# A change to a kernel

A Trainium2 kernel in raw Bass. Each change is traced through the code before it is run; then its result is given, and at the end why.

## The inputs

From the reference program:

~~~python
D_MODEL = 1024
BATCH = 1
SEQ = 512
DEPTH = 1
DEC_BATCH = 8
DEC_SEQ = 8
PAST_LEN = 4096
PAGE_SIZE = 128
H_R = 4
DK_R = 128
DV_R = 256
QK_R = H_R * DK_R
V_R = H_R * DV_R
H_M = 4
DH_M = 256
W_M = H_M * DH_M
CONV_W = 4
N_KEYS = 128
N_EXPERTS = N_KEYS * N_KEYS
P_HEADS = 8
P_DKEY = 256
P_HALF = P_DKEY // 2
P_TOPK = 16
P_BLOCK = 256
CHUNK = 128
ROPE_BASE = 10000.0
EPS = 1e-6
IN_SIZES = (QK_R, QK_R, V_R, V_R, W_M, W_M, W_M, H_M, H_M, D_MODEL, D_MODEL)
IN_WIDTH = 2 * QK_R + 2 * V_R + 3 * W_M + 2 * H_M + 2 * D_MODEL
kernel_name = 'hybrid_retention_mlstm_peer_step'
_drawn_inputs = setup_inputs
def setup_inputs(seed: int = 0) -> dict:
    key = jax.random.key(seed)
    ks = jax.random.split(key, 32)
    f32 = jnp.float32
    def nrm(k, shape, scale):
        return jax.random.normal(k, shape, f32) * scale
    def gain(k, shape):
        return 1.0 + 0.01 * jax.random.normal(k, shape, f32)
    return {
        'x_prompt': nrm(ks[0], (BATCH, SEQ, D_MODEL), 1.0),
        'x_sample': nrm(ks[1], (DEC_BATCH, DEC_SEQ, D_MODEL), 1.0),
        'state_ret': nrm(ks[2], (DEPTH, DEC_BATCH, H_R, DK_R, DV_R), 2.0),
        'state_mlstm_C': nrm(ks[3], (DEPTH, DEC_BATCH, H_M, DH_M, DH_M), 0.5),
        'state_mlstm_n': nrm(ks[4], (DEPTH, DEC_BATCH, H_M, DH_M), 0.5),
        'state_mlstm_m': nrm(ks[5], (DEPTH, DEC_BATCH, H_M), 1.0),
        'state_conv': nrm(ks[6], (DEPTH, DEC_BATCH, CONV_W - 1, W_M), 1.0),
        'norm1_g': gain(ks[7], (DEPTH, D_MODEL)),
        'w_in': nrm(ks[8], (DEPTH, D_MODEL, IN_WIDTH), D_MODEL ** -0.5),
        'b_i': nrm(ks[9], (DEPTH, H_M), 0.1),
        'b_f': 3.0 + nrm(ks[10], (DEPTH, H_M), 0.5),
        'conv_w': nrm(ks[11], (DEPTH, CONV_W, W_M), 0.5),
        'conv_b': nrm(ks[12], (DEPTH, W_M), 0.02),
        'w_mq': nrm(ks[13], (DEPTH, H_M, DH_M, DH_M), DH_M ** -0.5),
        'w_mk': nrm(ks[14], (DEPTH, H_M, DH_M, DH_M), DH_M ** -0.5),
        'ret_norm_g': gain(ks[15], (DEPTH, H_R, DV_R)),
        'mlstm_norm_g': gain(ks[16], (DEPTH, H_M, DH_M)),
        'w_br': nrm(ks[17], (DEPTH, V_R, D_MODEL), V_R ** -0.5),
        'w_bm': nrm(ks[18], (DEPTH, W_M, D_MODEL), W_M ** -0.5),
        'w_out': nrm(ks[19], (DEPTH, D_MODEL, D_MODEL), D_MODEL ** -0.5),
        'norm2_g': gain(ks[20], (DEPTH, D_MODEL)),
        'w_pq': nrm(ks[21], (DEPTH, D_MODEL, P_HEADS * P_DKEY), D_MODEL ** -0.5),
        'sub_keys1': nrm(ks[22], (DEPTH, N_KEYS, P_HALF), P_HALF ** -0.5),
        'sub_keys2': nrm(ks[23], (DEPTH, N_KEYS, P_HALF), P_HALF ** -0.5),
        'expert_u': nrm(ks[24], (DEPTH, N_EXPERTS, D_MODEL), D_MODEL ** -0.5),
        'expert_v': nrm(ks[25], (DEPTH, N_EXPERTS, D_MODEL), P_HEADS ** -0.5),
        'norm_f_g': gain(ks[26], (D_MODEL,)),
    }
def setup_inputs(seed=0):
    import zlib
    import numpy as np
    out = dict(_drawn_inputs(seed))
    spreads = {}
    factors = {'ret_norm_g': 25.065, 'mlstm_norm_g': 28.388, 'norm2_g': 12.685, 'norm_f_g': 31.276}
    for name, (base, spread) in spreads.items():
        noise = np.random.default_rng([zlib.crc32(name.encode()), seed]).standard_normal(out[name].shape)
        drawn = base * np.exp(spread * noise) if base else spread * noise
        out[name] = __import__('jax').numpy.asarray(drawn.astype(out[name].dtype))
    for name, factor in factors.items():
        out[name] = (out[name] * factor).astype(out[name].dtype)
    return out
~~~

## The kernel

This version passes the check below. Parts that the changes do not touch are left out, as marked.

~~~python
import math
import numpy as np
import concourse.bass as bass
from concourse import mybir
from contextlib import ExitStack
F32 = mybir.dt.float32
F32R = mybir.dt.float32r
U32 = mybir.dt.uint32
ACT = mybir.ActivationFunctionType
ALU = mybir.AluOpType
AX = mybir.AxisListType.X
P = 128
D = 1024
KD = D // P
SEQ = 512
NB = 8
TS = 8
NS = NB * TS
NCH = SEQ // P
NT = NCH + 1
TOK = SEQ + NS
HALF_TOK = TOK // 2
PAST = 4096
H = 4
DK = 128
DV = 256
DH = 256
CW = 4
QK_R = H * DK
V_R = H * DV
PH = 8
NKEY = 128
TOPK = 16
# ... lines 34 to 38 left out
GRP = 512
C_QKVG = 0
C_XM = 2 * QK_R + 2 * V_R
C_VM = C_XM + D
C_IF = C_XM + 3 * D
C_GR = C_IF + 2 * H
C_GM = C_GR + D
# ... lines 46 to 48 left out
FIRST, LAST = (0, 1), (2, 3, 4)
FIRST_TOK = len(FIRST) * P
LAST_TOK = TOK - FIRST_TOK
def _log_gamma():
    return np.log1p(-np.exp2(-5.0 - np.arange(H, dtype=np.float32))).astype(np.float32)
def _tables():
    t = {}
    lg = _log_gamma()
    half = DK // 2
# ... lines 58 to 66 left out
    scale = np.float32(DK ** -0.5)
# ... lines 68 to 97 left out
    where, at, parts = {}, 0, []
    for k, v in t.items():
        v = np.ascontiguousarray(v, dtype=np.float32)
        where[k] = (at, v.shape[1])
        at += v.shape[1]
# ... lines 103 to 105 left out
NTAB = _TABLES.shape[1]
COLS = ["norm1_g", "norm2_g", "ret_norm_g", "mlstm_norm_g", "conv_b", "conv_w0", "conv_w1", "conv_w2", "conv_w3"]
class Arena:
    def __init__(self, tensor, words):
        self.tensor, self.words, self.top = tensor, words, 0
        self.upper, self.upper_words = None, 0
    def set_upper(self, tensor, words):
        self.upper, self.upper_words = tensor, words
    def take(self, *shape, at=None):
        n = int(np.prod(shape))
        if at is None and self.top < self.words < self.top + n:
            self.top = self.words
        a = self.top if at is None else at
        if at is None:
            self.top += n
        if a < self.words:
            assert a + n <= self.words, (a, n, self.words)
            v = self.tensor[:, a:a + n]
        else:
            a -= self.words
            assert a + n <= self.upper_words, (a, n, self.upper_words)
            v = self.upper[:, a:a + n]
        if len(shape) == 1:
            return v
        names = "abcd"[:len(shape)]
        return v.rearrange("p (" + " ".join(names) + ") -> p " + " ".join(names),
                           **{k: s for k, s in zip(names[1:], shape[1:])})
class Chain:
    def __init__(self, eng, sem):
        self.eng, self.sem, self.n = eng, sem, 0
    def then(self, ins):
        self.n += 1
        ins.then_inc(self.sem, 1)
        self.eng.wait_ge(self.sem, self.n)
def rows(c):
    return P if c < NCH else NS
def bc(ap, *shape):
    return ap.unsqueeze(len(shape) - 1).to_broadcast(list(shape))
def mid(ap, n, *shape):
    return ap.unsqueeze(1).to_broadcast(list(shape))
class SplitProducts:
    UK = 2
    U = KD // UK
    def __init__(self, sem, prefix, xs, ws, wf, nf, products, short=None):
        self.short = short
        self.xs, self.ws, self.wf, self.nf, self.products = xs, ws, wf, nf, products
        self.arrived = [sem(f"{prefix}_w_arrived{i}") for i in range(nf)]
        self.hi, self.lo, self.steps = sem(prefix + "_split_hi"), sem(prefix + "_split_lo"), sem(prefix + "_steps")
    def start(self, g):
        if isinstance(self.products, int):
            if self.short and isinstance(g, int) and g > self.short:
                return self.short * (self.U - 1 + self.products) + (g - self.short) * (self.U - 1 + len(FIRST))
            return g * (self.U - 1 + self.products)
        return g * (self.U - 1) + sum(self.products[0:g])
    def unit_done(self, g, u):
        return self.start(g) + u + 1 if u < self.U - 1 else self.start(g + 1)
    def product_done(self, g, j):
        return self.start(g) + self.U - 1 + j + 1
    def load(self, sp, g, u, first, weight):
        if not first or u >= self.nf:
            sp.wait_ge(self.lo, self.U * g + (u + 1 - self.nf))
        sp.dma_start(self.wf[:, u % self.nf], weight[:, u * self.UK:(u + 1) * self.UK, :]).then_inc(self.arrived[u % self.nf], 16)
    def split_hi(self, act, g, u, first, x=None):
        act.wait_ge(self.arrived[u % self.nf], 16 * ((self.U // self.nf) * g + (u // self.nf + 1)))
# ... lines 170 to 173 left out
        k = slice(u * self.UK, (u + 1) * self.UK)
        if x is not None:
            act.activation(self.xs[:, 0, k, :], x[:, k, :], ACT.Copy)
        act.activation(self.ws[:, u % 2, 0], self.wf[:, u % self.nf], ACT.Copy).then_inc(self.hi, 1)
    def split_lo(self, dve, g, u, x=None):
        dve.wait_ge(self.hi, self.U * g + (u + 1))
        k = slice(u * self.UK, (u + 1) * self.UK)
        if x is not None:
            dve.tensor_tensor(self.xs[:, 1, k, :], x[:, k, :], self.xs[:, 0, k, :].bitcast(F32), ALU.subtract)
        dve.tensor_tensor(self.ws[:, u % 2, 1], self.wf[:, u % self.nf], self.ws[:, u % 2, 0].bitcast(F32),
                          ALU.subtract).then_inc(self.lo, 1)
    def multiply(self, pe, g, bank, token_major, free, tiles=NT):
        passes = ((0, 0), (0, 1), (1, 0))
        for u in range(self.U):
            pe.wait_ge(self.lo, self.U * g + (u + 1))
            for j in range(tiles if token_major else GRP // P):
                if u == 0:
                    free(j)
                for kk in range(self.UK):
                    k = u * self.UK + kk
                    for xp, wp in passes:
                        flags = dict(start=k == 0 and xp + wp == 0, stop=k == KD - 1 and xp == 1)
                        w = self.ws[:, u % 2, wp, kk]
                        if token_major:
                            ins = pe.matmul(bank[j][0:rows(j), :], self.xs[:, xp, k, j * P:j * P + rows(j)], w, **flags)
                        else:
                            for half in range(2):
                                ins = pe.matmul(bank[2 * j + half][:, 0:HALF_TOK], w[:, j * P:(j + 1) * P],
                                                self.xs[:, xp, k, half * HALF_TOK:(half + 1) * HALF_TOK], **flags)
# ... lines 203 to 206 left out
def program(nc, I, O):
    with ExitStack() as ctx:
        LOWER = NTAB + len(COLS) * KD + 4 * KD * TOK + NT * H * (DH + 1) + NT * D + NT * 2 * H
        UPPER = 53200 - LOWER
        SPLIT = 2 * KD * TOK + 2 * 2 * SplitProducts.UK * GRP
        A = Arena(ctx.enter_context(nc.sbuf_tensor("lower", [P, LOWER], F32)), LOWER)
        bank = [ctx.enter_context(nc.psum_tensor(f"bank{i}", [P, GRP], F32)) for i in range(8)]
        tab = A.take(NTAB)
        T = {k: tab[:, a:a + n] for k, (a, n) in _WHERE.items()}
# ... lines 216 to 218 left out
        yrT = A.take(KD, TOK)
        BASE = A.top
        held = []
        def sem(name):
            held.append(nc.alloc_semaphore(name=name))
            return held[-1]
# ... lines 225 to 230 left out
        env = dict(nc=nc, I=I, O=O, A=A, bank=bank, T=T, tab=tab, cols=cols, col=col, xnT=xnT, yrT=yrT, sem=sem)
        def plain_upper(stack, name):
            A.set_upper(stack.enter_context(nc.sbuf_tensor(name, [P, UPPER], F32)), UPPER)
        def split_upper(stack, name):
            A.set_upper(stack.enter_context(nc.sbuf_tensor(name, [P, UPPER - SPLIT], F32)), UPPER - SPLIT)
            xs = stack.enter_context(nc.sbuf_tensor(name + "_x_split", [P, 2 * KD * TOK], F32R))
            ws = stack.enter_context(nc.sbuf_tensor(name + "_w_split", [P, 2 * 2 * SplitProducts.UK * GRP], F32R))
            env["xs"] = xs[:, :].rearrange("p (s k t) -> p s k t", s=2, k=KD)
            env["ws"] = ws[:, :].rearrange("p (r s k c) -> p r s k c", r=2, s=2, k=SplitProducts.UK)
        def split_part(stack, name, tokens, uk):
            x_words, w_words = 2 * KD * tokens, 2 * 2 * uk * GRP
            A.set_upper(stack.enter_context(nc.sbuf_tensor(name, [P, UPPER - x_words - w_words], F32)), UPPER - x_words - w_words)
            xs = stack.enter_context(nc.sbuf_tensor(name + "_x_split", [P, x_words], F32R))
            ws = stack.enter_context(nc.sbuf_tensor(name + "_w_split", [P, w_words], F32R))
            env["xs"] = xs[:, :].rearrange("p (s k t) -> p s k t", s=2, k=KD)
            env["ws"] = ws[:, :].rearrange("p (r s k c) -> p r s k c", r=2, s=2, k=uk)
        proj = A.take(NT, 2 * QK_R + 2 * V_R)
        PROJ_END = A.top
        with ExitStack() as upper:
            split_upper(upper, "upper1")
            norm_and_retention_projection(env, proj)
        A.top = PROJ_END
        with ExitStack() as upper:
            plain_upper(upper, "upper2")
            retention(env, proj)
        A.top = BASE
        v = A.take(NT, H, DH + 1)
        o = A.take(NT, D)
        kT = A.take(KD, TOK)
        qT = A.take(KD, TOK)
        gates = A.take(NT, 2 * H)
        assert A.top == LOWER
        with ExitStack() as upper:
            split_upper(upper, "upper3")
            mlstm_projection(env, v, o, kT, qT, gates)
        A.top = LOWER
# ... lines 267 to 271 left out
        hmT = qT
        A.top = BASE
        x1 = A.take(NT, D)
        xn2 = A.take(NT, D)
        at_kT, at_qT = BASE + NT * H * (DH + 1) + NT * D, BASE + NT * H * (DH + 1) + NT * D + KD * TOK
        at_xnT, at_yrT = BASE - 2 * KD * TOK, BASE - KD * TOK
        keys = A.take(2, NKEY, at=3 * D)
        flat = lambda t: t.rearrange("p c d -> p (c d)")[:, 0:KD * LAST_TOK].rearrange("p (k t) -> p k t", k=KD)
        yr_last, hm_last = flat(x1[:, len(FIRST):, :]), flat(xn2[:, len(FIRST):, :])
        A.top = LOWER
        with ExitStack() as upper:
            words = split_part(upper, "upper5", FIRST_TOK, 2)
            env["xn2T"] = A.take(KD, FIRST_TOK, at=at_kT)
            env["junk"] = A.take(D, at=at_kT + KD * FIRST_TOK)
            retire()
            early = (A.take(Merge.NF, 1, GRP, at=0), [sem(f"p6m_w_arrived{i}") for i in range(Merge.NF)])
            merge_first(env, hmT, x1, xn2, keys, yr_last, hm_last, early)
            release()
        A.top = LOWER
        with ExitStack() as upper:
            split_part(upper, "upper6", LAST_TOK, 1)
            homes = [None, at_kT + KD * LAST_TOK, at_qT, at_qT + 2 * D, at_yrT, at_yrT + 2 * D, at_xnT, at_xnT + 2 * D]
            env["junk"] = A.take(D, at=2 * D)
            env["kT_low"] = A.take(KD, LAST_TOK, at=at_kT)
            experts(env, x1, xn2, keys, yr_last, hm_last, homes, early)
def transpose_tile(pe, src, ident, banks, n, last_sem, before=None):
# ... lines 298 to 306 left out
def norm_and_retention_projection(env, proj):
    nc, I, A, T, bank, sem = (env[k] for k in ("nc", "I", "A", "T", "bank", "sem"))
    xnT, col = env["xnT"], env["col"]
    NF = 4
    wf = A.take(NF, SplitProducts.UK, GRP)
    ms = A.take(NT, 1)
    x, junk = proj[:, :, 0:D], proj[:, 0, D:2 * D]
    NG = proj.shape[2] // GRP
    i0 = _WHERE["ident"][0]
    NALL = (2 * QK_R + V_R) // GRP
    split = SplitProducts(sem, "p1", env["xs"], env["ws"], wf, NF, NT, NALL)
    U = split.U
# ... lines 319 to 322 left out
    w_in = I["w_in"].rearrange("(k p) c -> p k c", p=P)
    with nc.Block() as block:
        @block.sync
        def _(sp):
            for c in range(NCH):
                sp.dma_start(x[:, c, :], I["x_prompt"][c * P:(c + 1) * P, :]).then_inc(loaded[c], 16)
                if c == 0:
                    sp.dma_start(T["ident"], I["tables"][:, i0:i0 + P]).then_inc(ident, 16)
                    sp.dma_start(env["cols"].rearrange("p a b -> p (a b)"), I["cols"]).then_inc(ident, 16)
            sp.dma_start(x[0:NS, NCH, :], I["x_sample"]).then_inc(loaded[NCH], 16)
            for u in range(U):
                split.load(sp, 0, u, True, w_in[:, :, 0:GRP])
            sp.dma_start(env["tab"][:, 0:i0], I["tables"][:, 0:i0]).then_inc(tables, 16)
            sp.dma_start(env["tab"][:, i0 + P:], I["tables"][:, i0 + P:]).then_inc(tables, 16)
            with sp.Fori(1, NG) as g:
                for u in range(U):
                    split.load(sp, g, u, False, w_in[:, :, bass.ds(g * GRP, GRP)])
            sp.wait_ge(tables, 32)
        @block.scalar
        def _(act):
            for c in range(NT):
# ... lines 344 to 349 left out
                act.activation(ms[0:n, c, :], ms[0:n, c, :], ACT.Sqrt, bias=EPS, scale=1.0 / D).then_inc(roots, 1)
            def copy_out(g):
                for c in range(len(FIRST) if isinstance(g, int) and g >= NALL else NT):
                    n = rows(c)
                    act.wait_ge(split.steps, split.product_done(g, c))
                    act.activation(proj[0:n, c, bass.ds(g * GRP, GRP)], bank[c][0:n, :], ACT.Copy).then_inc(copied, 1)
            act.wait_ge(kept, 2 * NT)
            for u in range(U):
                split.split_hi(act, 0, u, True, xnT)
            with act.Fori(1, NALL) as g:
                split.split_hi(act, g, 0, False)
                copy_out(g - 1)
                for u in range(1, U):
                    split.split_hi(act, g, u, False)
            for g in range(NALL, NG):
                split.split_hi(act, g, 0, False)
                copy_out(g - 1)
                for u in range(1, U):
                    split.split_hi(act, g, u, False)
            copy_out(NG - 1)
        @block.vector
        def _(dve):
# ... lines 372 to 389 left out
            for u in range(U):
                split.split_lo(dve, 0, u, xnT)
            with dve.Fori(1, NG) as g:
                for u in range(U):
                    split.split_lo(dve, g, u)
        @block.tensor
        def _(pe):
# ... lines 397 to 402 left out
                transpose_tile(pe, x[:, c, :], T["ident"], bank[6:8], rows(c), turned, free)
            split.multiply(pe, 0, bank, True, lambda c: None)
            with pe.Fori(1, NALL) as g:
                split.multiply(pe, g, bank, True, lambda c: pe.wait_ge(copied, NT * (g - 1) + (c + 1)))
            for g in range(NALL, NG):
                before = NT * (NALL - 1) if g == NALL else NT * NALL + len(FIRST) * (g - 1 - NALL)
                split.multiply(pe, g, bank, True, lambda c: pe.wait_ge(copied, before + c + 1), len(FIRST))
def retention(env, proj):
    nc, I, O, A, T, bank, sem = (env[k] for k in ("nc", "I", "O", "A", "T", "bank", "sem"))
    yrT, col = env["yrT"], env["col"]
    rr = A.take(2, 2 * H, DK)
    part = A.take(4, 2 * H, DK // 2)
    qT, kT, qdT = A.take(H, P), A.take(H, P), A.take(H, P)
    kd = A.take(H, DK)
    prob = A.take(H, P)
    S = A.take(H, DV)
    y = A.take(2, H, DV)
    stats, mv, rstd = A.take(H, 6), A.take(H, 2), A.take(H)
    SS = A.take(H, NB, DV)
    qz = A.take(H, NB, NS)
    kz = A.take(H, NB, DK)
    gamma = np.exp(_log_gamma())
    cdec = [float(np.exp(_log_gamma()[h] * L)) for L in (P, TS) for h in range(H)]
    states, silu = sem("p2_states"), sem("p2_silu")
    own, pool_own, rotated = sem("p2_own"), sem("p2_pool_own"), sem("p2_rotated")
# ... lines 428 to 434 left out
    def rotate(eng, chain, c):
        n = rows(c)
        k_ = "s" if c == NCH else "p"
        qk = proj[0:n, c, 0:2 * QK_R].rearrange("p (h two d) -> p h two d", two=2, d=DK // 2)
        cs = T["rope"].rearrange("p (t two d) -> p t two d", t=NT, two=2)[0:n, c]
        for i, (x, f) in enumerate(((0, 0), (1, 1), (0, 1), (1, 0))):
            ins = eng.tensor_tensor(part[0:n, i], qk[:, :, x, :],
                                    mid(cs[:, f, :], 2 * H, n, 2 * H, DK // 2), ALU.mult)
# ... lines 443 to 445 left out
        eng.tensor_tensor(rr[0:n, c % 2, :, 0:DK // 2], part[0:n, 0], part[0:n, 1], ALU.subtract)
        eng.tensor_tensor(rr[0:n, c % 2, :, DK // 2:], part[0:n, 2], part[0:n, 3], ALU.add).then_inc(rotated, 1)
        eng.wait_ge(rotated, c + 1)
        if c:
            eng.wait_ge(kv, c)
        eng.tensor_tensor(kd[0:n], rr[0:n, c % 2, H:2 * H], bc(T["ret_kdec_" + k_][0:n], n, H, DK), ALU.mult).then_inc(kd_out, 1)
    with nc.Block() as block:
        @block.sync
        def _(sp):
            for h in range(H):
                sp.dma_start(SS[:, h], I["state_ret"].rearrange("b h k v -> h k b v")[h]).then_inc(states, 16)
            sp.wait_ge(new_state, NCH * H)
            sp.dma_start(O["ret_p"].rearrange("h k v -> k h v"), S).then_inc(stored, 16)
            for h in range(H):
                sp.wait_ge(new_state, NCH * H + NB * (h + 1))
                sp.dma_start(O["ret_s"].rearrange("b h k v -> h k b v")[h], SS[:, h]).then_inc(stored, 16)
            sp.wait_ge(stored, 16 * (H + 1))
        @block.scalar
        def _(act):
            for c in FIRST:
                n = rows(c)
# ... lines 467 to 491 left out
        def _(pool):
            chain = Chain(pool, pool_own)
            pool.wait_ge(rotated, 1)
# ... lines 495 to 498 left out
        def _(dve):
            chain = Chain(dve, own)
            def mask_k(c):
                n = rows(c)
                if c == NCH:
                    dve.wait_ge(kd_out, c + 1)
                    for h in range(H):
                        dve.tensor_tensor(kz[0:n, h], mid(kd[0:n, h, :], NB, n, NB, DK),
                                          bc(T["batch_rows"][0:n], n, NB, DK), ALU.mult).then_inc(masked, 1)
# ... lines 508 to 542 left out
            def head_norm(c):
                n = rows(c)
                yc = y[0:n, c % 2]
                dve.wait_ge(y_out, 2 * (c + 1))
                for h in range(H):
                    ins = dve.bn_stats(stats[0:n, h], yc[:, h])
                chain.then(ins)
                for h in range(H):
                    ins = dve.bn_aggr(mv[0:n, h], stats[0:n, h])
                ins.then_inc(var, 1)
                dve.wait_ge(root, c + 1)
                chain.then(dve.reciprocal(rstd[0:n, :], rstd[0:n, :]))
                for h in range(H):
                    ins = dve.tensor_scalar(yc[:, h], yc[:, h], mv[0:n, h, 0:1], rstd[0:n, h:h + 1], ALU.subtract, ALU.mult)
                if c in LAST:
                    ins.then_inc(yn, 1)
                    return
                chain.then(ins)
                dve.wait_ge(silu, len(FIRST))
                yr = yc.rearrange("p h v -> p (h v)")
                dve.tensor_tensor(yr, yr, proj[0:n, c, 2 * QK_R + V_R:], ALU.mult).then_inc(yn, 1)
            def keep_y(c):
                n = rows(c)
                for half in range(2):
                    dve.wait_ge(yturned, 2 * c + half + 1)
                    k = 4 * half
                    dve.tensor_tensor(yrT[:, k:k + 4, c * P:c * P + n], quarter(bank[7], n),
                                      bc(col["ret_norm_g"][:, k:k + 4], P, 4, n), ALU.mult).then_inc(ykept, 1)
            rotate(dve, chain, 0)
            weigh(0)
            for c in range(NCH):
                new_states(c)
                weigh(c + 1)
                if c:
                    keep_y(c - 1)
                head_norm(c)
            mask_k(NCH)
            keep_y(NCH - 1)
            new_states(NCH)
            head_norm(NCH)
            keep_y(NCH)
        @block.tensor
        def _(pe):
            def scores_of(c):
                n = rows(c)
                pe.wait_ge(rotated, c + 1)
                for side in range(2):
                    if c:
                        pe.wait_ge((q_out, k_out)[side], c)
                    for h in range(H):
                        ins = pe.transpose(bank[side][:, h * P:h * P + n], rr[0:n, c % 2, side * H + h, :], T["ident"][0:n, 0:n])
# ... lines 594 to 660 left out
            state_products(NCH)
            turn_y(NCH)
def token_tiles_of(half):
    if half == 0:
        return [(0, HALF_TOK, False)]
    return [(HALF_TOK, SEQ - HALF_TOK, False), (SEQ, NS, True)]
def mlstm_projection(env, v, o, kT, qT, gates):
    nc, I, O, A, T, bank, sem = (env[k] for k in ("nc", "I", "O", "A", "T", "bank", "sem"))
    xnT, col = env["xnT"], env["col"]
    PAD = CW - 1
    xm = kT.rearrange("p k t -> p (k t)")[:, 0:KD * (PAD + SEQ)].rearrange("p (k t) -> p k t", k=KD)
    xs = A.take(KD, NB * (PAD + TS)).rearrange("p k (b t) -> p k b t", b=NB)
    xcT = qT
    NF = 2
    wf = A.take(NF, SplitProducts.UK, GRP)
    wqk = A.take(2, KD, DH)
    wif = A.take(KD, 2 * H)
    bias = A.take(2 * H)
    past = A.take(D, at=0)
    tails = A.take(KD, (NB + 1) * PAD)
    tail_rows = past
    NTAIL = (NB + 1) * PAD
    past_read, small, wqk_in = sem("p3_past_read"), sem("p3_small"), sem("p3_wqk")
    past_turned, past_in, cleared = sem("p3_past_turned"), sem("p3_past_in"), sem("p3_cleared")
    xm_copied, copied = sem("p3_xm_copied"), sem("p3_copied")
    if_done, if_kept = sem("p3_if_done"), sem("p3_if_kept")
    own, conv, act_out = sem("p3_own"), sem("p3_conv"), sem("p3_silu")
    tail_in, tail_turned, tail_out = sem("p3_tail_in"), sem("p3_tail_turned"), sem("p3_tail_out")
    products_qk, q_kept, k_kept, stored = (sem("p3_" + n) for n in ("products_qk", "q_kept", "k_kept", "stored"))
    w_in = I["w_in"].rearrange("(k p) c -> p k c", p=P)
    NG = 3 * D // GRP
    XG = D // GRP
    NB4 = GRP // P
    split = SplitProducts(sem, "p3", env["xs"], env["ws"], wf, NF, [NB4] * XG + [NT] * XG + [len(FIRST)] * XG)
    U = split.U
    def copies(g):
        return sum(split.products[XG:g])
    EH = DH // P
    def weight(g):
        return w_in[:, :, C_XM + g * GRP:C_XM + (g + 1) * GRP]
    with nc.Block() as block:
        @block.sync
        def _(sp):
            sp.dma_start(past[0:NB * PAD, :], I["state_conv"]).then_inc(past_read, 16)
            for g in range(NG):
                for u in range(U):
                    split.load(sp, g, u, g == 0, weight(g))
                if g == 0:
                    sp.dma_start(wif, w_in[:, :, C_IF:C_IF + 2 * H]).then_inc(small, 16)
                    sp.dma_start(bias, I["bias"].broadcast_to([P, 2 * H])).then_inc(small, 16)
                    sp.dma_start(wqk[:, 0], I["w_mq"].rearrange("h (k p) e -> p (h k) e", p=P)).then_inc(wqk_in, 16)
                    sp.dma_start(wqk[:, 1], I["w_mk"].rearrange("h (k p) e -> p (h k) e", p=P)).then_inc(wqk_in, 16)
            sp.wait_ge(tail_out, 2)
            sp.dma_start(O["conv_p"], tail_rows[0:PAD, :]).then_inc(stored, 16)
            sp.dma_start(O["conv_s"], tail_rows[PAD:NTAIL, :]).then_inc(stored, 16)
            sp.wait_ge(stored, 32)
        @block.scalar
        def _(act):
            act.wait_ge(cleared, 1)
            def copy_xm(g):
                for b in range(NB4):
                    j = g * NB4 + b
                    act.wait_ge(split.steps, split.product_done(g, b))
                    for half in range(2):
                        for t0, m, sample in token_tiles_of(half):
                            src = bank[2 * b + half][:, t0 - half * HALF_TOK:t0 - half * HALF_TOK + m]
                            if sample:
                                act.activation(xs[:, j, :, PAD:], src.rearrange("p (b t) -> p b t", b=NB), ACT.Copy).then_inc(xm_copied, 1)
                            else:
                                act.activation(xm[:, j, PAD + t0:PAD + t0 + m], src, ACT.Copy)
            def copy_out(g):
                for c in range(split.products[g]):
                    n = rows(c)
                    act.wait_ge(split.steps, split.product_done(g, c))
                    if g < 2 * XG:
                        h = 2 * (g - XG)
                        act.activation(v[0:n, c, h:h + 2, 0:DH], bank[c][0:n, :].rearrange("p (h e) -> p h e", h=2),
                                       ACT.Copy).then_inc(copied, 1)
                    else:
                        act.activation(o[0:n, c, (g - 2 * XG) * GRP:(g - 2 * XG + 1) * GRP], bank[c][0:n, :], ACT.Sigmoid).then_inc(copied, 1)
            for g in range(NG):
                for u in range(U):
                    split.split_hi(act, g, u, g == 0, xnT if g == 0 else None)
                    if u == 0 and g:
                        (copy_xm if g <= XG else copy_out)(g - 1)
# ... lines 746 to 756 left out
        def _(dve):
# ... lines 758 to 760 left out
            dve.memset(xm[:, :, 0:PAD], 0.0).then_inc(cleared, 1)
            dve.wait_ge(past_turned, 1)
            dve.tensor_copy(xs[:, :, :, 0:PAD],
                            bank[5][:, 0:KD * NB * PAD].rearrange("p (k b t) -> p k b t", k=KD, b=NB)).then_inc(past_in, 1)
            dve.wait_ge(past_in, 1)
            dve.wait_ge(cleared, 1)
            def convolve(j):
# ... lines 768 to 770 left out
                for i in range(CW):
                    w = col[f"conv_w{i}"][:, j:j + 1]
                    for out, src in ((out_p, xm[:, j, i:i + SEQ]), (out_s, xs[:, j, :, i:i + TS])):
# ... lines 774 to 777 left out
                    if j == KD - 1 and i == CW - 1:
# ... lines 779 to 781 left out
            for g in range(NG):
                for u in range(U):
                    split.split_lo(dve, g, u, xnT if g == 0 else None)
                    if XG <= g < 2 * XG and u % 2:
                        for b in range(2):
                            convolve((g - XG) * NB4 + 2 * (u // 2) + b)
                if g == 2 * XG - 1:
                    tv = tails.rearrange("p k (b t) -> p k b t", t=PAD)
                    dve.tensor_copy(tv[:, :, 0, :], xm[:, :, SEQ:SEQ + PAD])
                    dve.tensor_copy(tv[:, :, 1:, :], xs[:, :, :, TS:TS + PAD]).then_inc(tail_in, 1)
# ... lines 792 to 795 left out
            for half in range(2):
                dve.wait_ge(tail_turned, half + 1)
                dve.tensor_copy(tail_rows[0:NTAIL, half * GRP:(half + 1) * GRP], bank[5 + half][0:NTAIL, :]).then_inc(tail_out, 1)
# ... lines 799 to 804 left out
        def _(pe):
            pe.wait_ge(past_read, 16)
            n = NB * PAD
            for k in range(KD):
                ins = pe.transpose(bank[5][:, k * n:(k + 1) * n], past[0:n, k * P:(k + 1) * P], T["ident"][0:n, 0:n])
            ins.then_inc(past_turned, 1)
            pe.wait_ge(past_in, 1)
            for g in range(NG):
                def free(j, g=g):
                    if 1 <= g < XG:
                        pe.wait_ge(xm_copied, NB4 * (g - 1) + j + 1)
                    elif g == XG:
                        pe.wait_ge(xm_copied, NB4 * (g - 1) + j // 2 + 1)
                    elif g > XG:
                        pe.wait_ge(copied, copies(g - 1) + j + 1)
                split.multiply(pe, g, bank, g >= XG, free, split.products[g])
                if g == XG:
                    pe.wait_ge(xm_copied, KD)
                    pe.wait_ge(small, 32)
# ... lines 824 to 835 left out
            pe.wait_ge(wqk_in, 32)
# ... lines 837 to 852 left out
def mlstm(env, v, o, kT, qT, gates):
    nc, I, O, A, T, bank, sem = (env[k] for k in ("nc", "I", "O", "A", "T", "bank", "sem"))
# ... lines 855 to 879 left out
    S = {x: sem("p4_" + x) for x in names}
# ... lines 881 to 891 left out
    with nc.Block() as block:
# ... lines 893 to 897 left out
        def _(sp):
            def load(h):
                for e in range(2):
                    sp.dma_start(Cs[:, h % 2, :, e, 0:DH], C_dram[h][:, :, e, :]).then_inc(S[f"loads{h % 2}"], 16)
            sp.dma_start(n_rows[0:NB * H, :], I["state_n"]).then_inc(S["small"], 16)
            for s in range(NB):
                sp.dma_start(m_prev[s * TS:(s + 1) * TS, 1, :], I["state_m"][s:s + 1, :].broadcast_to([TS, H])).then_inc(S["small"], 16)
            load(0)
            load(1)
            for h in range(H):
                for part in range(2):
                    sp.wait_ge(S["Cs_new"], 2 * NB * h + NB * (part + 1))
# ... lines 910 to 972 left out
        def _(dve):
# ... lines 974 to 985 left out
            dve.wait_ge(S["small"], 16 * (NB + 1))
# ... lines 987 to 1179 left out
        def _(pe):
# ... lines 1181 to 1186 left out
            pe.wait_ge(S["small"], 16 * (NB + 1))
# ... lines 1188 to 1324 left out
class Merge:
    XG = D // GRP
    NB4 = GRP // P
    NF = 4
    def __init__(self, env, name, tiles, uk, sets, turn_banks, xn, yr, hm, branch, x1, xn2, g_row, lead=None, query=None, early=None):
        I, A, sem = env["I"], env["A"], env["sem"]
        self.tiles, self.UK, self.U, self.turn_banks = tiles, uk, KD // uk, turn_banks
        self.sets, self.operands, self.branch, self.merged, self.query = sets, (xn, yr, hm), branch, branch[0], query
        self.lead, self.lead_query, self.lead_free = lead if lead else (None, None, None)
        QG = 2 * PH // self.NB4
        self.L = QG if lead else 0
        self.late = 2 * self.XG if lead else 0
        self.base = self.L + self.late
        self.GATES, self.BRANCHES, self.QUERIES = (self.base + self.XG * i for i in (2, 4, 5))
        self.NG = self.QUERIES + (QG if query else 0)
        self.x1, self.xn2, self.g_row, self.xn2T, self.junk = x1, xn2, g_row, env["xn2T"], env["junk"]
        self.xs, self.ws, self.ident = env["xs"], env["ws"], env["T"]["ident"]
        self.wf = early[0] if early else A.take(self.NF, uk, GRP)
        self.early = early
        self.ms = A.take(NT, 1)
        self.m = len(tiles)
        self.n = sum(rows(c) for c in tiles)
        def blocks_of(weight):
            return weight.rearrange("(k p) c -> p k c", p=P)
        w_in = blocks_of(I["w_in"])
        whole = [w_in[:, :, C_GR:C_GR + D], w_in[:, :, C_GM:C_GM + D], blocks_of(I["w_br"]), blocks_of(I["w_bm"]), blocks_of(I["w_out"])]
        w_pq = blocks_of(I["w_pq"])
        queries = [w_pq[:, :, j * GRP:(j + 1) * GRP] for j in range(QG)]
        own_gates = [w_in[:, :, C_QKVG + 2 * QK_R + V_R:C_XM], w_in[:, :, C_XM + 2 * D:C_IF]]
        self.weights = queries[0:self.L]
        self.weights += [own_gates[i // self.XG][:, :, (i % self.XG) * GRP:(i % self.XG + 1) * GRP] for i in range(self.late)]
        self.weights += [whole[g // self.XG][:, :, (g % self.XG) * GRP:(g % self.XG + 1) * GRP] for g in range(5 * self.XG)]
        self.weights += queries[0:self.NG - self.QUERIES]
        self.opened, self.applied = sem(name + "_opened"), sem(name + "_applied")
        self.arrived = early[1] if early else [sem(f"{name}_w_arrived{i}") for i in range(self.NF)]
        (self.hi, self.lo, self.steps, self.xin, self.row, self.sig, self.gated, self.merge, self.own, self.x1_in, self.squares,
         self.roots, self.normed, self.turned, self.xn2T_in, self.kept) = (sem(f"{name}_{n}") for n in (
             "split_hi", "split_lo", "steps", "x", "row", "sigmoids", "gated", "merged", "own", "x1", "squares",
             "roots", "normed", "turned", "xn2T", "kept"))
        self.norm_steps = self.m + 3
    def products(self, g):
# ... lines 1366 to 1386 left out
    def load(self, sp, g, u):
        i = self.U * g + u
        if i < self.NF and self.early:
            return
        if i >= self.NF:
            sp.wait_ge(self.lo, i - self.NF + 1)
        sp.dma_start(self.wf[:, u % self.NF], self.weights[g][:, u * self.UK:(u + 1) * self.UK, :]).then_inc(self.arrived[u % self.NF], 16)
    def scalar(self, act):
        m, U, NB4 = self.m, self.U, self.NB4
        def split_hi(g, u):
            act.wait_ge(self.arrived[u % self.NF], 16 * ((U // self.NF) * g + u // self.NF + 1))
# ... lines 1398 to 1405 left out
            act.activation(self.ws[:, u % 2, 0], self.wf[:, u % self.NF], ACT.Copy).then_inc(self.hi, 1)
# ... lines 1407 to 1411 left out
        def open_gates(g):
            e = g - self.L
            for j in range(NB4):
                act.wait_ge(self.steps, self.product_done(g, j))
                if e >= self.XG:
                    act.wait_ge(self.applied, NB4 * (e - self.XG) + j + 1)
                act.activation(self.branch[0][:, (e % self.XG) * NB4 + j, :], self.bank(g, j)[:, 0:self.n],
                               ACT.Silu if e < self.XG else ACT.Sigmoid).then_inc(self.opened, 1)
        def mean_square(i):
# ... lines 1421 to 1426 left out
            act.activation(self.ms[0:n, c, :], self.ms[0:n, c, :], ACT.Sqrt, bias=EPS, scale=1.0 / D).then_inc(self.roots, 1)
# ... lines 1428 to 1438 left out
        for g in range(self.NG + 1):
# ... lines 1440 to 1451 left out
            for u in range(U):
                if g == self.BRANCHES:
                    act.wait_ge(self.merge, self.UK * (u + 1))
                if g == self.GATES and u == 0 and self.late:
                    act.wait_ge(self.applied, NB4 * self.late)
# ... lines 1457 to 1459 left out
                if u == 1 and self.base < g <= self.GATES:
                    if self.L and g == self.base + 1:
                        act.wait_ge(self.applied, NB4 * self.late)
# ... lines 1463 to 1472 left out
    def vector(self, dve):
        m, U, NB4 = self.m, self.U, self.NB4
# ... lines 1475 to 1484 left out
        def times_branch(g):
            which = (g - self.GATES) // self.XG
            for j in range(NB4):
                k = (g % self.XG) * NB4 + j
                dve.wait_ge(self.steps, self.product_done(g, j))
                dve.wait_ge(self.sig, which * self.XG * NB4 + k + 1)
                v = self.branch[which][:, k, :]
                dve.tensor_tensor(v, v, self.bank(g, j)[:, 0:self.n], ALU.mult).then_inc(self.gated, 1)
        def apply_gates(g):
            e = g - self.L
            for j in range(NB4):
                k = (e % self.XG) * NB4 + j
                dve.wait_ge(self.opened, NB4 * e + j + 1)
                y = self.operands[1 + e // self.XG][:, k, :]
                dve.tensor_tensor(y, y, self.branch[0][:, k, :], ALU.mult).then_inc(self.applied, 1)
        def add_branches(g):
            for j in range(NB4):
                k = (g % self.XG) * NB4 + j
                dve.wait_ge(self.gated, self.XG * NB4 + k + 1)
                dve.tensor_tensor(self.merged[:, k], self.merged[:, k], self.branch[1][:, k], ALU.add).then_inc(self.merge, 1)
        def add_x(g, i):
            c, n = self.tiles[i], rows(self.tiles[i])
            dve.wait_ge(self.steps, self.product_done(g, i))
            x = self.x1[0:n, c, (g % self.XG) * GRP:(g % self.XG + 1) * GRP]
# ... lines 1509 to 1515 left out
        for g in range(self.NG + 1):
# ... lines 1517 to 1534 left out
            for u in range(U):
                if g == self.GATES and u == 0 and self.late:
                    dve.wait_ge(self.applied, NB4 * self.late)
# ... lines 1538 to 1549 left out
    def tensor(self, pe):
        m, U, NB4 = self.m, self.U, self.NB4
        def free(g, j):
# ... lines 1553 to 1555 left out
            if p < self.L:
                pe.wait_ge(self.kept, NB4 * p + j + 1)
            elif p < self.base:
                pe.wait_ge(self.opened, NB4 * (p - self.L) + j + 1)
            elif p < self.GATES:
                pe.wait_ge(self.sig, NB4 * (p - self.base) + j + 1)
            elif p < self.BRANCHES:
                pe.wait_ge(self.gated, NB4 * (p - self.GATES) + j + 1)
            elif p < self.QUERIES:
                pe.wait_ge(self.x1_in, m * (p - self.BRANCHES) + j + 1)
            else:
                pe.wait_ge(self.kept, NB4 * (self.L + p - self.QUERIES) + j + 1)
# ... lines 1568 to 1575 left out
        def multiply(g, u):
            token_major = self.BRANCHES <= g < self.QUERIES
            pe.wait_ge(self.lo, U * g + u + 1)
            for j in range(self.products(g)):
                if u == 0:
                    free(g, j)
                for kk in range(self.UK):
                    k = u * self.UK + kk
                    for xp, wp in ((0, 0), (0, 1), (1, 0)):
                        flags = dict(start=k == 0 and xp + wp == 0, stop=k == KD - 1 and xp == 1)
                        w = self.ws[:, u % 2, wp, kk]
                        if token_major:
                            n = rows(self.tiles[j])
                            ins = pe.matmul(self.bank(g, j)[0:n, :], self.xs[:, xp, k, j * P:j * P + n], w, **flags)
                        else:
                            n = self.columns(g)
                            ins = pe.matmul(self.bank(g, j)[:, 0:n], w[:, j * P:(j + 1) * P], self.xs[:, xp, k, 0:n], **flags)
# ... lines 1593 to 1610 left out
class Pace:
    def __init__(self, units):
        self.units, self.done = units, 0
# ... lines 1614 to 1620 left out
def merge_first(env, hmT, x1, xn2, keys, yr_last, hm_last, early):
    nc, I, A, bank, sem = (env[k] for k in ("nc", "I", "A", "bank", "sem"))
    xnT, yrT = env["xnT"], env["yrT"]
    branch = [A.take(KD, FIRST_TOK), A.take(KD, FIRST_TOK)]
    g_row = A.take(D)
    first = slice(0, FIRST_TOK)
    merge = Merge(env, "p5", FIRST, 2, [bank[0:4], bank[4:8]], [bank[2:4], bank[6:8]], xnT[:, :, first], yrT[:, :, first],
                  hmT[:, :, first], branch, x1, xn2, g_row)
    moved = sem("p5_moved")
    with nc.Block() as block:
        @block.gpsimd
        def _(pool):
            for s in env["finished"]:
                pool.sem_clear(s)
        @block.sync
        def _(sp):
            for g in range(merge.NG):
                for u in range(merge.U):
                    merge.load(sp, g, u)
                if g == 0:
                    for c in FIRST:
                        sp.dma_start(x1[:, c, :], I["x_prompt"][c * P:(c + 1) * P, :]).then_inc(merge.xin, 16)
                    sp.dma_start(g_row, I["norm2_row"].broadcast_to([P, D])).then_inc(merge.row, 16)
                    sp.dma_start(yr_last, yrT[:, :, FIRST_TOK:]).then_inc(moved, 16)
                    sp.dma_start(hm_last, hmT[:, :, FIRST_TOK:]).then_inc(moved, 16)
                    sp.dma_start(keys[:, 0], I["keys1"]).then_inc(moved, 16)
                    sp.dma_start(keys[:, 1], I["keys2"]).then_inc(moved, 16)
            w_pq = I["w_pq"].rearrange("(k p) c -> p k c", p=P)
            for u in range(merge.NF):
                sp.dma_start(early[0][:, u], w_pq[:, u:u + 1, 0:GRP]).then_inc(early[1][u], 16)
            sp.wait_ge(moved, 64)
        @block.scalar
        def _(act):
            Pace(merge.scalar(act)).all()
        @block.vector
        def _(dve):
# ... lines 1657 to 1660 left out
def experts(env, x1, xn2, keys, yr_last, hm_last, homes, early):
    nc, I, O, A, T, bank, sem = (env[k] for k in ("nc", "I", "O", "A", "T", "bank", "sem"))
# ... lines 1663 to 1667 left out
    NROUND = len(FIRST) * G_TILE
# ... lines 1669 to 1679 left out
    at, at_f, found = A.take(2, TOPK), A.take(2, TOPK), A.take(2, TOPK)
# ... lines 1681 to 1683 left out
    g_row = A.take(D)
# ... lines 1685 to 1690 left out
    def lead_query(b):
        per = [t.shape[1] // FIRST_TOK for t in spare]
        for t, n in zip(spare, per):
            if b < n:
                return t[:, b * FIRST_TOK:(b + 1) * FIRST_TOK]
            b -= n
    scored = sem("p6_scored")
    merge = Merge(env, "p6m", LAST, 1, [bank[2:6]], [bank[2:4], bank[4:6]], env["xnT"][:, :, FIRST_TOK:], yr_last, hm_last,
                  branch, x1, xn2, g_row, lead=(lead_x, lead_query, (scored, NROUND // 2)), query=query, early=early)
    UNITS = merge.NG * merge.U + 1 + merge.norm_steps + 1
    ring = [A.take(2 * D, at=a) if a else A.take(2 * D) for a in homes]
    R = len(ring)
# ... lines 1703 to 1715 left out
    arrived = [sem(f"p6_arrived{i}") for i in range(R)]
# ... lines 1717 to 1736 left out
    def searches(g, k):
        if g == 0 and k < PARTS // 2:
            return [(1, 2 * k), (1, 2 * k + 1)]
        if g == 0 and k >= 10:
            return [(2, part) for part in range((k - 10) * PARTS // 6, (k - 9) * PARTS // 6)]
# ... lines 1742 to 1753 left out
    with nc.Block() as block:
        @block.sync
        def _(sp):
            for g in range(merge.NG):
                for u in range(merge.U):
                    if g == merge.QUERIES and u == merge.NF:
                        sp.wait_ge(merge.normed, len(LAST))
                        sp.dma_start(xn2[NS:P, NCH, :], xn2[0:NS, NCH, :]).then_inc(doubled, 16)
                        sp.dma_start(g_row, I["normf_row"].broadcast_to([P, D])).then_inc(ready, 16)
                    merge.load(sp, g, u)
                if g == merge.base + merge.XG:
                    sp.wait_ge(scored, NROUND // 2)
                    sp.dma_start(g_row, I["norm2_row"].broadcast_to([P, D])).then_inc(merge.row, 16)
                if g == merge.GATES + 1:
                    sp.wait_ge(merge.lo, merge.U * (merge.GATES + 1))
                    for c in LAST:
                        src = I["x_prompt"][c * P:(c + 1) * P, :] if c < NCH else I["x_sample"]
# ... lines 1771 to 1778 left out
        def _(pool):
            numbers = table.bitcast(U32)
            for n in range(NSLOTS):
# ... lines 1782 to 1788 left out
                pool.indirect_dma_start(ring[place(n)], None, I["experts"],
                                        bass.IndirectOffsetOnAxis(numbers[:, g, k:k + 1], 0)).then_inc(arrived[place(n)], 16)
        @block.vector
        def _(dve):
            chain = Chain(dve, own)
            pk, tp, atu = picks.bitcast(U32), top_p.bitcast(U32), at.bitcast(U32)
            def top16(r, part):
# ... lines 1796 to 1798 left out
                elif part <= LINKS:
                    dve.wait_ge(link, LINKS * r + part)
# ... lines 1801 to 1850 left out
            def dot(n):
                g, k = n // TOPK, n % TOPK
                u = ring[place(n)][:, 0:D]
                dve.wait_ge(arrived[place(n)], 16 * (turn_of(n) + 1))
# ... lines 1855 to 1900 left out
        def _(act):
# ... lines 1902 to 1904 left out
            def norm_root(c):
# ... lines 1906 to 1909 left out
                act.activation(ms[0:n, c, :], ms[0:n, c, :], ACT.Sqrt, bias=EPS, scale=1.0 / D).then_inc(roots, 1)
# ... lines 1911 to 1948 left out
        def _(pe):
# ... lines 1950 to 1965 left out
            pe.wait_ge(merge.kept, merge.NB4)
            score(0)
            for n in range(NSLOTS):
# ... lines 1969 to 1971 left out
                if n % TOPK == 0 and pair_of(g) is not None:
# ... lines 1973 to 1975 left out
                    pe.wait_ge(merge.kept, merge.NB4 * (merge.L + min(i - NROUND // 2 + 1, PH // 2)))
                    score(i)
                if n in SCORE_AT:
                    i = SCORE_AT[n]
                    pe.wait_ge(kept_scores, i - 1)
                    pe.wait_ge(merge.kept, merge.NB4 * min(i + 1, merge.L))
# ... lines 1982 to 2017 left out
def kernel(**inputs):
# ... lines 2019 to 2022 left out
    I = {k[3:]: nc.dram_tensor(k, v.shape, mybir.dt.from_np(v.dtype), kind="ExternalInput").ap() for k, v in arrays.items()}
    O = {k: nc.dram_tensor(f"out_{k}", s, F32, kind="ExternalOutput").ap() for k, s in OUTS.items()}
# ... lines 2025 to 2027 left out
~~~

## The check

Each version is built for the chip and then run in the instruction-level simulator with its race detector on. The run must end, and the outputs must be finite and agree with the reference within bounds. A version can fail by a data race, a semaphore race, a deadlock, NaN or inf, wrong values, a read of memory that it has not written, or a refusal by the build. The simulator fills memory that was never written with NaN and refuses most reads of bytes that still belong to an earlier tile.

## Change 1, to the kernel above

~~~diff
--- before.py
+++ after.py
@@ -146,10 +146,10 @@
 class SplitProducts:
     UK = 2
     U = KD // UK
-    def __init__(self, sem, prefix, xs, ws, wf, nf, products, short=None):
+    def __init__(self, sem, prefix, xs, ws, wf, nf, products, short=None, arrived=None):
         self.short = short
         self.xs, self.ws, self.wf, self.nf, self.products = xs, ws, wf, nf, products
-        self.arrived = [sem(f"{prefix}_w_arrived{i}") for i in range(nf)]
+        self.arrived = arrived if arrived else [sem(f"{prefix}_w_arrived{i}") for i in range(nf)]
         self.hi, self.lo, self.steps = sem(prefix + "_split_hi"), sem(prefix + "_split_lo"), sem(prefix + "_steps")
     def start(self, g):
         if isinstance(self.products, int):
@@ -252,6 +252,8 @@
         A.top = PROJ_END
         with ExitStack() as upper:
             plain_upper(upper, "upper2")
+            env["mlstm_early"] = (A.take(D, at=0), A.take(2, SplitProducts.UK, GRP, at=LOWER), sem("p3_past_read"),
+                                  [sem(f"p3_w_arrived{i}") for i in range(2)])
             retention(env, proj)
         A.top = BASE
         v = A.take(NT, H, DH + 1)
@@ -411,9 +413,9 @@
     nc, I, O, A, T, bank, sem = (env[k] for k in ("nc", "I", "O", "A", "T", "bank", "sem"))
     yrT, col = env["yrT"], env["col"]
     rr = A.take(2, 2 * H, DK)
-    part = A.take(4, 2 * H, DK // 2)
     qT, kT, qdT = A.take(H, P), A.take(H, P), A.take(H, P)
     kd = A.take(H, DK)
+    part = A.take(4, 2 * H, DK // 2)
     prob = A.take(H, P)
     S = A.take(H, DV)
     y = A.take(2, H, DV)
@@ -454,6 +456,12 @@
         def _(sp):
             for h in range(H):
                 sp.dma_start(SS[:, h], I["state_ret"].rearrange("b h k v -> h k b v")[h]).then_inc(states, 16)
+            sp.wait_ge(rotated, NT)
+            past, wf, past_read, arrived = env["mlstm_early"]
+            w_xm = env["I"]["w_in"].rearrange("(k p) c -> p k c", p=P)[:, :, C_XM:C_XM + GRP]
+            sp.dma_start(past[0:NB * (CW - 1), :], I["state_conv"]).then_inc(past_read, 16)
+            for u in range(2):
+                sp.dma_start(wf[:, u], w_xm[:, u * SplitProducts.UK:(u + 1) * SplitProducts.UK, :]).then_inc(arrived[u], 16)
             sp.wait_ge(new_state, NCH * H)
             sp.dma_start(O["ret_p"].rearrange("h k v -> k h v"), S).then_inc(stored, 16)
             for h in range(H):
@@ -578,8 +586,8 @@
                 head_norm(c)
             mask_k(NCH)
             keep_y(NCH - 1)
+            head_norm(NCH)
             new_states(NCH)
-            head_norm(NCH)
             keep_y(NCH)
         @block.tensor
         def _(pe):
@@ -669,10 +677,10 @@
     xnT, col = env["xnT"], env["col"]
     PAD = CW - 1
     xm = kT.rearrange("p k t -> p (k t)")[:, 0:KD * (PAD + SEQ)].rearrange("p (k t) -> p k t", k=KD)
+    NF = 2
+    wf = A.take(NF, SplitProducts.UK, GRP)
     xs = A.take(KD, NB * (PAD + TS)).rearrange("p k (b t) -> p k b t", b=NB)
     xcT = qT
-    NF = 2
-    wf = A.take(NF, SplitProducts.UK, GRP)
     wqk = A.take(2, KD, DH)
     wif = A.take(KD, 2 * H)
     bias = A.take(2 * H)
@@ -680,7 +688,7 @@
     tails = A.take(KD, (NB + 1) * PAD)
     tail_rows = past
     NTAIL = (NB + 1) * PAD
-    past_read, small, wqk_in = sem("p3_past_read"), sem("p3_small"), sem("p3_wqk")
+    past_read, small, wqk_in = env["mlstm_early"][2], sem("p3_small"), sem("p3_wqk")
     past_turned, past_in, cleared = sem("p3_past_turned"), sem("p3_past_in"), sem("p3_cleared")
     xm_copied, copied = sem("p3_xm_copied"), sem("p3_copied")
     if_done, if_kept = sem("p3_if_done"), sem("p3_if_kept")
@@ -691,7 +699,7 @@
     NG = 3 * D // GRP
     XG = D // GRP
     NB4 = GRP // P
-    split = SplitProducts(sem, "p3", env["xs"], env["ws"], wf, NF, [NB4] * XG + [NT] * XG + [len(FIRST)] * XG)
+    split = SplitProducts(sem, "p3", env["xs"], env["ws"], wf, NF, [NB4] * XG + [NT] * XG + [len(FIRST)] * XG, arrived=env["mlstm_early"][3])
     U = split.U
     def copies(g):
         return sum(split.products[XG:g])
@@ -701,10 +709,10 @@
     with nc.Block() as block:
         @block.sync
         def _(sp):
-            sp.dma_start(past[0:NB * PAD, :], I["state_conv"]).then_inc(past_read, 16)
             for g in range(NG):
                 for u in range(U):
-                    split.load(sp, g, u, g == 0, weight(g))
+                    if g or u >= NF:
+                        split.load(sp, g, u, g == 0, weight(g))
                 if g == 0:
                     sp.dma_start(wif, w_in[:, :, C_IF:C_IF + 2 * H]).then_inc(small, 16)
                     sp.dma_start(bias, I["bias"].broadcast_to([P, 2 * H])).then_inc(small, 16)
~~~

### Trace

1. The hunks in order.
- `SplitProducts` accepts ready-made `arrived` semaphores.
- The driver makes `mlstm_early`: `past` at word 0 (1024 words), `wf` at word LOWER (2048 words), `p3_past_read`, and two arrival semaphores.
- `retention` moves `part` behind `kd`.
- SP in `retention` waits `rotated` for NT and issues three DMAs.
- DVE runs `head_norm(NCH)` before `new_states(NCH)`.
- `mlstm_projection` takes `wf` before `xs`, reuses the semaphores, and drops the `past` load and the first two weight loads.

2. Semaphore counts. `split_hi` at g=0 waits `16 * (0 + (u // 2 + 1))`, so 16 for u=0 and u=1. Each early DMA adds 16 to its own `arrived[u]`. With `if g or u >= NF`, u=2 is loaded with `first` true and waits lo ≥ 1; it brings `arrived[0]` to 32, which the split waits for. `past_read` reaches 16 once, and PE waits 16. `p3_past_read` and `p3_w_arrived` are created once each, since `arrived` is passed in. The counts close.

3. Addresses of `part` and `wf`. KD*TOK is 8*576 = 4608. LOWER − BASE is 9216 + 5140 + 5120 + 40 = 19516. `proj` takes 5*3072 = 15360. `rr` (2048) ends at BASE+17408, the three transposes (1536) at 18944, and `kd` (512) at 19456. `part` needs 2048 and only 60 words are left, so `take` jumps to LOWER and `part` lies on upper words 0 to 2047. Early `wf` is 2*2*512 = 2048 words at the same place. In the next phase `A.top = LOWER` and `wf` is the first take, so it is again upper words 0 to 2047. Previously `part` fitted below LOWER and the four 512-word operands began the upper part, so the upper total is unchanged. The addresses match.

4. Is `part` dead when `wf` lands? Each `rotate` last reads `part` in the subtract and the add, and the add does `.then_inc(rotated, 1)`. NT = 5 increments come from five tiles, and the last means that tile 4's reads are over. The earlier tiles precede it: DVE does tile 0, and Pool starts with `pool.wait_ge(rotated, 1)`. `wf` is safe against `part`.

5. Is the destination of `past` dead at that wait? `tab = A.take(NTAB)` is the first take, so `A.take(D, at=0)` is table words 0 to 1023, and the DMA writes 24 partitions of all 1024 words. In the old code this load was issued in the next phase, after every retention instruction. Now it is issued inside retention, behind `rotated` ≥ 5 alone. The rope table has exactly NT*2*64 = 640 words (`t=NT, two=2`, 64 per half). Even if it is first, 384 of the words belong to something else. Those words cannot serve a later phase, because the passing kernel overwrites them at the start of the mLSTM projection. Any table held there is therefore for retention. The exact order is in left-out lines.

6. Which retention table reads are ordered before `rotated` = 5? Pool's trips: `rotate(3)` increments `rotated` to 4, waits kv ≥ 3 and writes `kd`; `rotate(4)` increments to 5 and only then waits kv ≥ 4 and reads `ret_kdec_s` in the `kd` product. So a retention table is read after the increment in program order, on printed lines. On PE, `scores_of(4)` begins with `pe.wait_ge(rotated, 5)`, so whatever weighting tile 4's scores need also follows. On DVE, `weigh(3)` follows `new_states(2)`, while Pool's last rotation is released by kv ≥ 3; the printed lines put nothing between SP's wait and `weigh(3)`. Rope is finished at this point.

7. Could a later wait on SP protect the tables? The DMAs follow `sp.wait_ge(rotated, NT)` directly; `new_state` waits come afterwards. The Trainium skill's big-picture page says that engines run independently and meet only through semaphores, so no program order helps. A DMA write of words 640 to 1023 on partitions 0 to 23 is unordered with the later reads of the table there: this follows to a failure for any table whose reads go on through tiles 3 and 4.

8. `head_norm(NCH)` earlier: it waits `y_out` ≥ 10 and `root` ≥ 5, both fed by other engines. PE ends with `state_products(NCH)` and `turn_y(NCH)`, the latter needing `yn`. Moving the norm forward delays `new_states`, and PE produces tile 4's y ahead of its state products if the tail order follows the earlier tiles; those lines are left out. `y`, `stats`, `mv` and `rstd` are not shared with the state update in the printed lines. No cycle shows.

9. Names. `wf` is written through the tensor `upper2` and read in the next phase through `upper3`, at equal addresses. With the two loads removed, nothing writes these 2048 words under `upper3` before `split_hi` at u=0 and u=1 reads them. The check refuses most reads of bytes that still belong to an earlier tile. The passing `early` weights differ: they sit at word 0 of the one lasting `lower` tensor. This is a second exposure, met one phase later. `past` is in `lower` and has no such problem.

10. Weighing. The semaphore counts and the `part` overlap close. Two faults remain: the early `past` write over table words that retention still reads, and the hand-over of `wf` between two tensors. The first is met during retention, before the projection reads `wf`. Its left-open point is the identity of the table beyond rope, but its width shows that rope alone does not fill the region. The forecast is a data race between the state_conv load and retention's table reads, with the stale-tile read as the runner-up.

Verdict before the run: it fails with a data race (chance of passing: 13 in 100).

### Result

The version failed with a data race.

~~~text
RaceCondition: Single-core race (core 0)
WRITE(lower) without proper synchronization with prior op READ(lower) which is DVE instruction #105, but this WRITE is only synchronized with DVE instructions through #84. The current op is SDMA packets on HWDGE queue of SP (qSPDynamicHW) engines 0,1,2,3,4,5,6,7,8,9,10,11 (#37 on engine 0).
Prior Instruction I-1039 : DVE TensorTensor wait:S[p2_scores]>=4 out=[dt.float32@upper2_set+2048:[[20516, 128], [1, 512]]] in=[dt.float32@bank2_set:[[512, 128], [1, 512]], dt.float32@lower_set+640:[[32684, 128], [1, 512]]] op=AluOpType.mult  update:S[p2_probs]++1
Current Instruction I-827 :  SP DMACopy wait:S[p2_rotated]>=5 out=[dt.float32@lower_set:[[32684, 24], [1, 1024]]] in=[dt.float32@in_state_conv_set:[[1024, 24], [1, 1024]]] queue=qSPDynamicHW mode=Copy oob_is_err=True cce_op=AluOpType.bypass single_packet=False ant_dge_precooked=True  update:S[p3_past_read]+=16
~~~

## Why change 1 failed

Another version passed the same check. Against the failing version (the hunks that bear on the fault; 6 others are left out):

~~~diff
--- before.py
+++ after.py
@@ -252,8 +252,6 @@
         A.top = PROJ_END
         with ExitStack() as upper:
             plain_upper(upper, "upper2")
-            env["mlstm_early"] = (A.take(D, at=0), A.take(2, SplitProducts.UK, GRP, at=LOWER), sem("p3_past_read"),
-                                  [sem(f"p3_w_arrived{i}") for i in range(2)])
             retention(env, proj)
         A.top = BASE
         v = A.take(NT, H, DH + 1)
@@ -456,12 +454,6 @@
         def _(sp):
             for h in range(H):
                 sp.dma_start(SS[:, h], I["state_ret"].rearrange("b h k v -> h k b v")[h]).then_inc(states, 16)
-            sp.wait_ge(rotated, NT)
-            past, wf, past_read, arrived = env["mlstm_early"]
-            w_xm = env["I"]["w_in"].rearrange("(k p) c -> p k c", p=P)[:, :, C_XM:C_XM + GRP]
-            sp.dma_start(past[0:NB * (CW - 1), :], I["state_conv"]).then_inc(past_read, 16)
-            for u in range(2):
-                sp.dma_start(wf[:, u], w_xm[:, u * SplitProducts.UK:(u + 1) * SplitProducts.UK, :]).then_inc(arrived[u], 16)
             sp.wait_ge(new_state, NCH * H)
             sp.dma_start(O["ret_p"].rearrange("h k v -> k h v"), S).then_inc(stored, 16)
             for h in range(H):
@@ -688,7 +680,7 @@
     tails = A.take(KD, (NB + 1) * PAD)
     tail_rows = past
     NTAIL = (NB + 1) * PAD
-    past_read, small, wqk_in = env["mlstm_early"][2], sem("p3_small"), sem("p3_wqk")
+    past_read, small, wqk_in = sem("p3_past_read"), sem("p3_small"), sem("p3_wqk")
     past_turned, past_in, cleared = sem("p3_past_turned"), sem("p3_past_in"), sem("p3_cleared")
     xm_copied, copied = sem("p3_xm_copied"), sem("p3_copied")
     if_done, if_kept = sem("p3_if_done"), sem("p3_if_kept")
@@ -709,10 +701,10 @@
     with nc.Block() as block:
         @block.sync
         def _(sp):
+            sp.dma_start(past[0:NB * PAD, :], I["state_conv"]).then_inc(past_read, 16)
             for g in range(NG):
                 for u in range(U):
-                    if g or u >= NF:
-                        split.load(sp, g, u, g == 0, weight(g))
+                    split.load(sp, g, u, g == 0, weight(g))
                 if g == 0:
                     sp.dma_start(wif, w_in[:, :, C_IF:C_IF + 2 * H]).then_inc(small, 16)
                     sp.dma_start(bias, I["bias"].broadcast_to([P, 2 * H])).then_inc(small, 16)
~~~

The rule comes from the message: a write must be synchronized with another engine's earlier reads of the same memory.

The added `past` DMA follows only `sp.wait_ge(rotated, NT)`. Its target is `A.take(D, at=0)`, so I-827 writes words 0 to 1023 of `lower` on 24 partitions. I-1039 on DVE reads 512 words from `lower_set+640`, words 640 to 1151, as a factor for `bank2`. The overlap is 384 words, 640 to 1023.

Words 0 to 639 match rope's 5*2*64 words, and `rotated` covers rope's reads. It does not cover all of DVE's reads of the table behind. I-1039 waits `p2_scores` ≥ 4, so it is likely `weigh(3)`, issued after `new_states(2)`; `weigh`'s body is left out. The DMA is ordered only through DVE #84, while the read is #105.

The repair deletes the early destination and the early DMAs. It puts the `state_conv` load back in the later block of `mlstm_projection`, after retention's table reads, as in the passing kernel. That cures the fault.

A chip would be harmed where the DMA lands first: the Trainium skill's big-picture page says that engines synchronize only through semaphores, and the table would then hold convolution state.

The trace in hindsight. Steps 5 to 7 decided it: 640 rope words, 384 others under `past`, and no wait tying SP to DVE's `weigh(3)`. The message confirms the offset 640, and its output at `upper2_set+2048` agrees with the layout of step 3, though the old order of takes puts `prob` there too. It also settles step 10's doubt: retention does read that region.



Steps 5 and 6 rested on left-out table order and on Pool's left-out trips; step 8 rested on left-out PE lines. The second exposure, in step 9, is neither confirmed nor refuted by the run: this race was reported first. The passing version does not have it, since `split.load` again runs for every unit in `mlstm_projection`, under `upper3`.

To carry over. When a load is hoisted into an earlier phase, list every reader of all the words it overwrites, and check that the wait before it covers each one. Here a wait on the rotations covered the rope words but not the table behind them.
